# A change to a kernel

A Trainium2 kernel in Tile. Each change is traced through the code before it is run; then its result is given, and at the end why.

## The inputs

From the reference program:

~~~python
D_MODEL = 1024
BATCH = 1
SEQ = 512
DEPTH = 2
N_MIXERS = 4
EPS = 1e-6
Q_BLOCK = 128
D_FF = 4 * D_MODEL
DSA_HEADS = 8
DSA_HEAD_DIM = D_MODEL // DSA_HEADS
IDX_HEADS = 8
IDX_DIM = 64
TOPK_MAX = 256
DSA_IN = 3 * D_MODEL + IDX_HEADS * IDX_DIM + IDX_DIM + IDX_HEADS
CONV_WIDTH = 31
MLA_HEADS = 16
MLA_Q_LORA = 384
MLA_KV_LORA = 256
MLA_NOPE = 64
MLA_ROPE = 32
MLA_V = 64
ROPE_THETA = 10000.0
MLA_IN = MLA_Q_LORA + MLA_KV_LORA + MLA_ROPE
GDN_HEADS = 8
GDN_DK = 128
GDN_DV = 128
GDN_CONV = 4
GDN_CHUNK = 64
GDN_HK = GDN_HEADS * GDN_DK
GDN_HV = GDN_HEADS * GDN_DV
GDN_IN = 2 * GDN_HK + 2 * GDN_HV + 2 * GDN_HEADS
_first_inputs = first_inputs
_narrow_inputs = first_inputs
N_EVEN = (DEPTH + 1) // 2
N_ODD = DEPTH // 2
NORM_EPS = 1e-6
RG_WIDTH = D_MODEL
RG_HEADS = 8
RG_HEAD_DIM = RG_WIDTH // RG_HEADS
RG_CONV = 4
RG_C = 8.0
RG_CONV_LEFT = 2
SC_WIDTH = D_MODEL
SC_CONV = 3
SC_CONV_LEFT = 1
EVEN_IN = 2 * RG_WIDTH + 4 * SC_WIDTH
EVEN_MIX = RG_WIDTH + SC_WIDTH
def setup_inputs(seed=0):
    out = dict(first_inputs(seed))
    for name, value in second_inputs(seed + 1).items():
        if name != "x":
            out[name + "_2"] = value
    return out
def setup_inputs(seed=0):
    import zlib
    import numpy as np
    out = dict(_drawn_inputs(seed))
    spreads = {}
    factors = {'even_norm_post_2': 2.693,
     'rg_conv_b_2': 8.0,
     'rg_gate_b_2': 8.0,
     'odd_norm_post_2': 3.616,
     'gla_norm_g_2': 3.165}
    for name, (base, spread) in spreads.items():
        noise = np.random.default_rng([zlib.crc32(name.encode()), seed]).standard_normal(out[name].shape)
        drawn = base * np.exp(spread * noise) if base else spread * noise
        out[name] = __import__('jax').numpy.asarray(drawn.astype(out[name].dtype))
    for name, factor in factors.items():
        out[name] = (out[name] * factor).astype(out[name].dtype)
    return out
~~~

## The kernel

This version passes the check below. Parts that the changes do not touch are left out, as marked.

~~~python
from contextlib import ExitStack
import concourse.bass as bass
import concourse.tile as tile
from concourse import mybir
from concourse._compat import with_exitstack
F32 = mybir.dt.float32
F32R = mybir.dt.float32r
U32 = mybir.dt.uint32
AF = mybir.ActivationFunctionType
ALU = mybir.AluOpType
PSUM = bass.MemoryType.PSUM
P = 128
NT = 512
KD = 8
EPS = 1e-6
NEG = -1e30
GONE = -3e38
TOPK = 128
TAPS = 31
NF = 64
WIN = 126
STEP = WIN - 30
NDFT = 3 * P + 2 * STEP
XZ = [("x", 0), ("x", 1), ("x", 2)]
# ... lines 25 to 28 left out
VEC = {}
_n = 0
for _name, _w in (
    ("gmix", 16), ("gmlp", 16), ("gfin", 8), ("bpw1", 16), ("bdw", 8),
    ("lng", 8), ("lnb", 8), ("bpw2", 8), ("epre", 8), ("epost", 8), ("rcw", 32), ("rcb", 8),
    ("rgb", 32), ("rlam", 16), ("scw", 24), ("opre", 8), ("opost", 8), ("bgl", 8), ("glg", 2),
    ("ikg", 1), ("ikb", 1), ("wtap", 8 * TAPS),
):
    VEC[_name] = _n
    _n += _w
NVEC = _n
NEED = 16
@with_exitstack
def tile_model(ctx, tc, xT, wall, gwall, vecs, opost, wglr, wdw, dft, out):
    nc = tc.nc
    act, dve, pool, pe = nc.scalar, nc.vector, nc.gpsimd, nc.tensor
    NCH = wall.shape[0]
    ctx.enter_context(tc.manual_schedule())
    const = ctx.enter_context(tc.tile_pool(name="const", bufs=1))
    stage = ctx.enter_context(tc.tile_pool(name="stage", bufs=1))
    ring = ctx.enter_context(tc.tile_pool(name="ring", bufs=1))
    big = ctx.enter_context(tc.tile_pool(name="big", bufs=1))
    ps = ctx.enter_context(tc.tile_pool(name="ps", bufs=1, space=PSUM))
    R = 3
    AHEAD = 4
    RGH, XAB, DCH, HDH, TKH, FIN = 0.7, 6, 2, 1.3, 1.5, 0.8
    PQ = 2
    XCUTS, WCUTS = [(0, 1), (1, 2), (2, 4), (4, 6), (6, 8)], {1: 256, 2: 512, 4: 768, 6: 1024}
    HEAT, NHEAT = 128, 10
    YF = (1, 2)
    YU, YA, YB = (1, 1), (2, 3), (3, 3)
    CUTS = [(dve, 3, 8), (act, 0, 2), (dve, 2, 3)]
    DIRECT, TG = 2, 0.6
    HS = 1
    AT, AV, ATH, ATW = 3, 5, 2, 3
    def psum(tag, name):
        n = {"mm": 3, "a": 2, "b": 2, "c": 1}[tag]
        return ps.tile([P, NT], F32, tag=tag, name=name, bufs=n)
    st = {"split": 0, "dma": 0, "lo": [dve], "own": None, "credit": 0.0, "rot": 0}
    staged, ready = {}, {}
    def dma_to(p):
        while st["dma"] <= min(p, NCH - 1):
            j = st["dma"]
            t = stage.tile([P, 1024], F32, tag="stg", name="stg", bufs=AHEAD)
            nc.sync.dma_start(t, wall[j])
            staged[j] = t
            st["dma"] += 1
    def slot(pool_, n):
        return [pool_.tile([P, 1024], F32R, tag=t, name=t, bufs=n) for t in ("whi", "wlo")]
    def split_to(i):
        while st["split"] <= min(i, NCH - 1):
            c = st["split"]
            dma_to(c + AHEAD - 1)
            src = staged.pop(c)
            own = st["own"](c) if st["own"] else None
            hi, lo = own or slot(ring, R)
            eng = st["lo"][c % len(st["lo"])]
            act.activation(hi, src, AF.Copy)
            eng.tensor_tensor(out=lo, in0=src, in1=hi, op=ALU.subtract)
            ready[c] = (hi, lo)
            st["split"] += 1
    cur = [0]
    def weights(ahead=None):
        i = cur[0]
        cur[0] += 1
        split_to(i + (R - 1 if ahead is None else ahead))
        return ready.pop(i)
    bg = []
    WAIT = 1
    def step(n=1.0):
        if n == "all":
            for g in list(bg):
                try:
                    next(g)
                except StopIteration:
                    bg.remove(g)
            return
        st["credit"] += n
        while st["credit"] >= 1.0 and bg:
            for g in list(bg):
                try:
                    if next(g) == WAIT:
                        continue
                    st["credit"] -= 1.0
                    bg.remove(g)
                    bg.insert(st["rot"], g)
                except StopIteration:
                    bg.remove(g)
                break
            else:
                break
        if not bg:
            st["credit"] = 0.0
    def drain():
        while bg:
            step()
    def mac(o, hi, lo, k, w, xh, xl, first, last, ns=slice(0, NT)):
        pe.matmul(o, lhsT=hi[:, w], rhs=xh[:, k, ns], start=first, stop=False)
        pe.matmul(o, lhsT=hi[:, w], rhs=xl[:, k, ns], start=False, stop=False)
        pe.matmul(o, lhsT=lo[:, w], rhs=xh[:, k, ns], start=False, stop=last)
    def chunk(o, xh, xl, hook=0, wt=None, ks=range(KD), ns=slice(0, NT)):
        hi, lo = wt or weights()
        for k in ks:
            mac(o, hi, lo, k, slice(k * P, (k + 1) * P), xh, xl, k == 0, k == KD - 1, ns)
            if k % 2 and hook:
                step(hook)
    HALVES = [slice(0, 64), slice(64, P)]
    HT = [slice(0, NT // 2), slice(NT // 2, NT)]
    def kouter2(xh, xl, lag, feed, after, tick=lambda: None, finish=None):
# ... lines 138 to 140 left out
        def part(half, k, n):
            hi, lo = wp[k]
            w = slice((n % 2) * 256, (n % 2) * 256 + 256)
            mac(outs[half][n // 2][:, w], hi, lo, k, slice(n * P, (n + 1) * P), xh, xl, k == 0 and n % 2 == 0, k == KD - 1 and n % 2 == 1, HT[half])
        for s in range(KD + lag):
            if s < KD:
                wp[s] = weights(0)
            for half, k in ((0, s), (1, s - lag)):
                if not 0 <= k < KD:
                    continue
                feed(half, k)
# ... lines 152 to 165 left out
    vec = const.tile([P, NVEC], F32, name="vec")
    nc.sync.dma_start(vec[:, :NEED], vecs[:, :NEED])
    def V(name, i=0, n=1):
        o = VEC[name] + i
        return vec[:, o:o + n]
    warm = const.tile([P, 1], F32, name="warm")
    dve.memset(warm, 0.0)
    act.activation(warm, warm, AF.Copy)
    h = big.tile([P, KD, NT], F32, name="h")
    XH = big.tile([P, KD, NT], F32R, name="XH")
    XL = big.tile([P, KD, NT], F32R, name="XL")
    w01 = [stage.tile([P, 1024], F32, tag="stg", name="stg", bufs=AHEAD) for c in range(2)]
    at = 0
# ... lines 179 to 185 left out
    rs = const.tile([P, NT], F32, name="rs")
# ... lines 187 to 191 left out
    ident = const.tile([P, P], F32, name="ident")
    dve.memset(ident, 1.0)
    pool.affine_select(ident, ident, pattern=[[-1, P]], compare_op=ALU.is_equal, fill=0.0, base=0, channel_multiplier=1)
    onesc = const.tile([P, 1], F32, name="onesc")
    dve.memset(onesc, 1.0 / 1024)
    eps = const.tile([P, 1], F32, name="eps")
# ... lines 198 to 200 left out
    rs2 = const.tile([P, NT], F32, name="rs2")
    sacc = const.tile([P, NT], F32, name="sacc")
    sacc2 = const.tile([P, NT], F32, name="sacc2")
    tmp_pool = [None]
    def tmp(name="t"):
        return tmp_pool[0].tile([P, NT], F32, tag="t", name=name, bufs=tmp_pool[1])
    def operand(k, g, ts=slice(0, NT), eng=dve):
        act.activation(XH[:, k, ts], h[:, k, ts], AF.Copy, scale=g)
        if eng is pool:
            t = tmp("hg")
            pool.tensor_scalar(t[:, ts], h[:, k, ts], g, None, op0=ALU.mult)
            pool.tensor_tensor(out=XL[:, k, ts], in0=t[:, ts], in1=XH[:, k, ts], op=ALU.subtract)
        else:
            dve.scalar_tensor_tensor(XL[:, k, ts], h[:, k, ts], g, XH[:, k, ts].bitcast(F32), op0=ALU.mult, op1=ALU.subtract)
    def add_sq(k, src, acc, scale=1.0, eng=pool):
        if k == 0:
            act.activation(acc, src, AF.Square, scale=scale)
        else:
            t = tmp("sq")[:, :src.shape[-1]]
            act.activation(t, src, AF.Square, scale=scale)
            eng.tensor_tensor(out=acc, in0=acc, in1=t, op=ALU.add)
    def prime(func):
        act.activation(warm, warm, func)
    def means(m, acc, col, scale_col, js=range(4)):
        for j in js:
            pe.matmul(m[:, col + j:col + j + 1], lhsT=acc[:, j * P:(j + 1) * P], rhs=scale_col, start=True, stop=True)
    def spread(dst, cols, js=range(4), tag="c"):
        b = psum(tag, "spread")
        for j in js:
            pe.transpose(b[:, j * P:(j + 1) * P], cols[:, j:j + 1].to_broadcast([P, P]), ident)
        s = slice(js[0] * P, (js[-1] + 1) * P)
        act.activation(dst[:, s], b[:, s], AF.Copy)
    def small(name):
        return const.tile([P, 4], F32, tag="small", name=name, bufs=6)
    def rsqrt_cols(dst, src):
        s = small("sd")
        n = src.shape[-1]
        act.activation(s[:, :n], src, AF.Sqrt, bias=eps)
        dve.reciprocal(dst, s[:, :n])
    rc = const.tile([P, 4], F32, name="rc")
    def stats(acc):
        m = psum("c", "mean")
        means(m, acc, 0, onesc)
        rsqrt_cols(rc, m[:, 0:4])
    def new_h(k, g):
        operand(k, g)
        add_sq(k, h[:, k, :], sacc)
    def split(dh, dl, src):
        act.activation(dh, src, AF.Copy)
        dve.tensor_tensor(out=dl, in0=src, in1=dh, op=ALU.subtract)
    with ExitStack() as d1:
        dp = d1.enter_context(tc.tile_pool(name="dsa", bufs=1))
        tmp_pool[:] = [dp, 5]
        kT = dp.tile([P, 8, NT], F32, name="kT")
        vS = dp.tile([P, 4, 1024], F32, name="vS")
        mb = [dp.tile([P, (j + 1) * P], F32, name=f"mb{j}") for j in range(4)]
        rT = dp.tile([P, 4], F32, name="rT")
        wiT = dp.tile([P, 4, 8], F32, name="wiT")
        ones64 = dp.tile([64, 64], F32, name="ones64")
# ... lines 260 to 263 left out
        at = 0
# ... lines 265 to 272 left out
        cur[0] = st["split"] = 2
        d2 = ExitStack()
        pre = d2.enter_context(tc.tile_pool(name="pre", bufs=1))
        qi = pre.tile([P, 8, NT], F32R, name="qi")
        qf = pre.tile([P, 4, NT], F32, name="qf")
        score = [None] + [pre.tile([P, (j + 1) * P], F32, name=f"score{j}") for j in range(1, 4)]
        work = [None] + [pre.tile([P, (j + 1) * P], F32, name=f"work{j}") for j in range(1, 4)]
        kiH = pre.tile([P, NT], F32R, name="kiH")
        kiL = pre.tile([P, NT], F32R, name="kiL")
        m8 = pre.tile([P, 8], F32, name="m8")
        kw = pre.tile([P, NT], F32, name="kw")
# ... lines 284 to 301 left out
        def qsplit(m):
            for i, (a, b) in enumerate((HALVES, HALVES[::-1])):
                act.activation(qi[a, 2 * m + i, :], qf[a, m, :], AF.Copy)
                dve.tensor_tensor(out=qi[b, 2 * m + i, :], in0=qf[a, m, :], in1=qi[a, 2 * m + i, :].bitcast(F32), op=ALU.subtract)
# ... lines 306 to 368 left out
        bg.extend(index(j) for j in range(1, 4))
# ... lines 370 to 392 left out
        ap = d1.enter_context(tc.tile_pool(name="att", bufs=1))
        OH = ap.tile([P, KD, NT], F32R, name="OH")
        OL = ap.tile([P, KD, NT], F32R, name="OL")
        sc = 128 ** -0.5
        heads = []
        def attend():
# ... lines 399 to 401 left out
            def logits(u):
# ... lines 403 to 407 left out
                mx = ap.tile([P, 1], F32, tag="mx", name="mx", bufs=4)
                dve.tensor_tensor_reduce(lm[:, :w], l[:, :w], mb[j], 1.0, GONE, op0=ALU.add, op1=ALU.max, accum_out=mx)
                nm = ap.tile([P, 1], F32, tag="nm", name="nm", bufs=4)
                dve.tensor_scalar(nm, mx, -sc, None, op0=ALU.mult)
                pr = ap.tile([P, NT], F32, tag="pr", name="pr", bufs=AT + 1)
                sm = ap.tile([P, 1], F32, tag="sm", name="sm", bufs=4)
                act.activation(pr[:, :w], lm[:, :w], AF.Exp, scale=sc, bias=nm, accum_out=sm)
                ri = ap.tile([P, 1], F32, tag="ri", name="ri", bufs=4)
# ... lines 416 to 418 left out
            def transp(u):
                hd, j = u
                pr = live[u]
                t = psum("b", "pT")
                for s in range(j + 1):
                    pe.transpose(t[:, s * P:(s + 1) * P], pr[:, s * P:(s + 1) * P], ident)
                pt = ap.tile([P, NT], F32, tag="pt", name="pt", bufs=AV - AT + 1)
                act.activation(pt[:, :(j + 1) * P], t[:, :(j + 1) * P], AF.Copy)
                live[u] = pt
            def pv(u):
                hd, j = u
                pt = live.pop(u)
                if j == 1:
                    onow[hd] = psum("c", "o")
                    pv((hd, 0))
                o = onow[hd]
                for s in range(j + 1):
                    pe.matmul(o[:, j * P:(j + 1) * P], lhsT=vS[:, s, hd * P:(hd + 1) * P], rhs=pt[:, s * P:(s + 1) * P], start=s == 0, stop=s == j)
                if j == 3:
                    split(OH[:, hd, :], OL[:, hd, :], o)
                    heads.append(hd)
# ... lines 440 to 452 left out
        for m in range(8):
            o = psum("mm", "q")
            chunk(o, XH, XL, hook=ATH if m else 0)
            q = dp.tile([P, NT], F32, tag="q", name="q", bufs=3)
# ... lines 457 to 460 left out
        def need(k):
            while k not in heads:
                step()
# ... lines 464 to 489 left out
    def mlp(after, halves=False):
        with ExitStack() as e:
            mp = e.enter_context(tc.tile_pool(name="mlp", bufs=1))
            tmp_pool[:] = [mp, 8]
            UH = mp.tile([P, KD, NT], F32R, name="UH")
            UL = mp.tile([P, KD, NT], F32R, name="UL")
            acc = mp.tile([P, KD, NT], F32, name="acc")
            ones = mp.tile([P, P], F32R, name="ones")
            sh = mp.tile([P, NT], F32R, name="sh")
            sl = mp.tile([P, NT], F32R, name="sl")
# ... lines 500 to 545 left out
    with ExitStack() as e:
        cp = e.enter_context(tc.tile_pool(name="conv", bufs=1))
        tmp_pool[:] = [cp, 6]
        y = cp.tile([P, KD, NT], F32, name="y")
        cd = cp.tile([P, NDFT], F32, name="cd")
# ... lines 551 to 557 left out
        WC = DIRECT * P
        Wf = [cp.tile([P, 1024 - WC], F32, name=f"Wf{i}") for i in range(2)]
        sS = cp.tile([P, NT], F32, name="sS")
        E1 = cp.tile([P, NT], F32, name="E1")
        dsum = sacc2
        ones128 = cp.tile([P, P], F32, name="ones128")
        pool.memset(ones128, 1.0 / P)
        ud = [cp.tile([P, TAPS - 1 + NT], F32, name=f"ud{m}") for m in range(DIRECT)]
        for t in ud:
            pool.memset(t[:, 0:TAPS - 1], 0.0)
        def first():
# ... lines 569 to 575 left out
            for i in range(2):
# ... lines 577 to 581 left out
                yield
        def centre(m, ts, last=False):
            ym = y[:, m, ts]
            dve.tensor_tensor(out=ym, in0=ym, in1=sS[:, ts], op=ALU.subtract)
            eng = dve if last else pool
            if m == DIRECT:
                act.activation(dsum[:, ts], ym, AF.Copy)
                act.activation(sacc[:, ts], ym, AF.Square)
            else:
                eng.tensor_tensor(out=dsum[:, ts], in0=dsum[:, ts], in1=ym, op=ALU.add)
                t = tmp("sq")
                act.activation(t[:, ts], ym, AF.Square)
                eng.tensor_tensor(out=sacc[:, ts], in0=sacc[:, ts], in1=t[:, ts], op=ALU.add)
        def conv(m, u, half, lag=0):
# ... lines 596 to 598 left out
            NW = 3 * P
# ... lines 600 to 602 left out
            uT = cp.tile([WIN, NW], F32, tag="uT", name="uT", bufs=2)
# ... lines 604 to 610 left out
            for i in range(2):
                q = cp.tile([P, NW], F32, tag="pq", name="pq", bufs=4)
# ... lines 613 to 659 left out
        def gate_half(m, o, ts=slice(0, NT)):
            w = ts.stop - ts.start
            t2 = tmp("t2")
            dve.tensor_tensor(out=t2[:, :w], in0=o[:, :w], in1=rs[:, ts], op=ALU.mult)
            sg = tmp("sg")
            act.activation(sg[:, :w], t2[:, :w], AF.Sigmoid, bias=V("bpw1", 8 + m))
            sgs[m] = sg
        def lin_half(m, o, ts=slice(0, NT), half=None):
# ... lines 668 to 670 left out
            if not half and m >= DIRECT:
                ud.append(cp.tile([P, TAPS - 1 + NT], F32, tag="u", name="u", bufs=4))
# ... lines 673 to 679 left out
        rc2 = cp.tile([P, 4], F32, name="rc2")
# ... lines 681 to 718 left out
        PACE = (2, 1)
        norms = [norm(0), norm(1)]
        def ln_a(m, ts):
            ym = y[:, m, ts]
            dve.tensor_tensor(out=ym, in0=ym, in1=rs2[:, ts], op=ALU.mult)
            dve.tensor_tensor(out=ym, in0=ym, in1=E1[:, ts], op=ALU.subtract)
        def ln_b(m, ts):
            ym = y[:, m, ts]
            z = tmp("z")
            sg = tmp("sg")
            act.activation(sg[:, ts], ym, AF.Sigmoid, scale=V("lng", m), bias=V("lnb", m))
            act.activation(z[:, ts], ym, AF.Identity, scale=V("lng", m), bias=V("lnb", m))
            zz[m] = (z, sg)
        def ln_c(m, ts):
            z, sg = zz[m]
            dve.tensor_tensor(out=z[:, ts], in0=z[:, ts], in1=sg[:, ts], op=ALU.mult)
        def ln_d(m, ts):
            z, sg = zz.pop(m)
            act.activation(XH[:, m, ts], z[:, ts], AF.Copy)
            eng = pool if m % 2 else dve
            eng.tensor_tensor(out=XL[:, m, ts], in0=z[:, ts], in1=XH[:, m, ts], op=ALU.subtract)
        sgs = {}
        st["lo"] = [pool]
        for c in range(10):
# ... lines 743 to 751 left out
            if c >= 2:
                while wait:
                    f, mm, oo = wait.pop(0)
                    f(mm, oo)
# ... lines 756 to 773 left out
        def advance(half, k):
            while fed[half] <= min(k + 2, KD - 1):
                if half in started:
                    next(norms[half], None)
                else:
                    step("all")
        outs = [None, None]
        def finish(half, n, o):
            for q in (n - 1, n):
                w = slice((q % 2) * 256, (q % 2) * 256 + 256)
                hn = h[:, q, HT[half]]
                dve.scalar_tensor_tensor(hn, o[:, w], V("bpw2", q), hn, op0=ALU.add, op1=ALU.add)
                operand(q, V("gmlp", 8 + q), HT[half], dve if q % 2 else pool)
        def after(half, k, outs):
            if (half, k) == (0, 0):
                split_to(c0 + 16 + 7)
            elif (half, k) == (1, 0):
                st["own"] = None
                st["lo"] = [dve]
            elif half and k in (5, 6):
                split_to(c0 + 16 + 3 + k)
        kouter2(XH, XL, 5, advance, after, lambda: step("all"), finish)
    gfe = const.tile([P, 8], F32, name="gfe")
    dve.tensor_tensor(out=gfe, in0=V("gfin", 0, 8), in1=V("epre", 0, 8), op=ALU.mult)
    def after_last(m):
        operand(m, gfe[:, m:m + 1])
        add_sq(m, h[:, m, :], sacc)
        add_sq(m, h[:, m, :], sacc2, scale=V("gfin", m))
    mlp(after_last, True)
    with ExitStack() as e:
        ep = e.enter_context(tc.tile_pool(name="even", bufs=1))
        tmp_pool[:] = [ep, 6]
        sz = ep.tile([P, KD, NT], F32, name="sz")
        yb = ep.tile([P, KD, NT], F32, name="yb")
        rq = ep.tile([P, NT], F32, name="rq")
        cx = ep.tile([P, 16], F32, name="cx")
        ncx = ep.tile([P, 16], F32, name="ncx")
        e2 = ExitStack()
        gp = e2.enter_context(tc.tile_pool(name="rg", bufs=1))
        def softplus_neg():
            lam = V("rlam", 0, 16)
            al = gp.tile([P, 16], F32, name="al")
            act.activation(al, lam, AF.Abs)
            ex = gp.tile([P, 16], F32, name="ex")
            act.activation(ex, al, AF.Exp, scale=-1.0)
            de = gp.tile([P, 16], F32, name="de")
            dve.tensor_scalar(de, ex, 2.0, None, op0=ALU.add)
            dve.reciprocal(de, de)
            s = gp.tile([P, 16], F32, name="s1")
            dve.tensor_tensor(out=s, in0=ex, in1=de, op=ALU.mult)
            s2 = gp.tile([P, 16], F32, name="s2")
            dve.tensor_tensor(out=s2, in0=s, in1=s, op=ALU.mult)
            pl = gp.tile([P, 16], F32, name="pl")
# ... lines 827 to 831 left out
            mn = gp.tile([P, 16], F32, name="mn")
# ... lines 833 to 836 left out
        def comb_a():
            m = psum("c", "mean")
            means(m, sacc, 0, onesc)
            means(m, sacc2, 4, onesc)
            rsqrt_cols(rc, m[:, 0:4])
            t, r2 = small("t"), small("r2")
            dve.tensor_tensor(out=t, in0=rc, in1=rc, op=ALU.mult)
            dve.tensor_tensor(out=t, in0=m[:, 4:8], in1=t, op=ALU.mult)
            rsqrt_cols(r2, t)
            dve.tensor_tensor(out=r2, in0=r2, in1=rc, op=ALU.mult)
            comb["r2"] = r2
        comb = {}
        def comb_b():
            spread(rs2, comb["r2"])
            spread(rs, rc, tag="b")
            pool.tensor_tensor(out=rq, in0=rs2, in1=rs2, op=ALU.mult)
        xas, zas, gw = {}, set(), {}
        def gate_split():
            t = gw.pop("st")
            wh = gp.tile([P, 1024], F32R, tag="gwh", name="gwh", bufs=1)
            wl = gp.tile([P, 1024], F32R, tag="gwl", name="gwl", bufs=1)
            act.activation(wh, t, AF.Copy)
            pool.tensor_tensor(out=wl, in0=t, in1=wh, op=ALU.subtract)
            gw["w"] = (wh, wl)
        def gate_load(g):
            t = gp.tile([P, 1024], F32, tag="gst", name="gst", bufs=1)
            nc.sync.dma_start(t, gwall[g])
            gw["st"] = t
        def rg(m):
# ... lines 866 to 868 left out
            u = gp.tile([P, NT], F32, tag="ua", name="ua", bufs=2)
# ... lines 870 to 874 left out
            uh = gp.tile([P, NT], F32R, tag="uah", name="uah", bufs=2)
            ul = gp.tile([P, NT], F32R, tag="ual", name="ual", bufs=2)
# ... lines 877 to 881 left out
            for d in range(2):
                for g in range(2):
# ... lines 884 to 889 left out
                    s = gp.tile([P, NT], F32, tag="ri", name="ri", bufs=5)
# ... lines 891 to 903 left out
            for d in range(2):
                t = gp.tile([P, NT], F32, tag="th", name="th", bufs=2)
# ... lines 906 to 909 left out
            for d in range(2):
                a = gp.tile([P, NT], F32, tag="aa", name="aa", bufs=2)
# ... lines 912 to 916 left out
            for d in range(2):
                act.activation(th[d], th[d], AF.Sqrt)
                dve.tensor_tensor(out=th[d], in0=si[d, 1], in1=th[d], op=ALU.mult)
                hh = gp.tile([P, NT], F32, tag="hh", name="hh", bufs=2)
# ... lines 921 to 946 left out
        def put_xa(m, o):
            xa = gp.tile([P, NT + 3], F32, tag="xa", name="xa", bufs=XAB)
            pool.memset(xa[:, 0:2], 0.0)
            pool.memset(xa[:, NT + 2:], 0.0)
            dve.tensor_tensor(out=xa[:, 2:NT + 2], in0=o, in1=rs2, op=ALU.mult)
            xas[m] = xa
            bg.append(rg(m))
        def do_za(m):
            o = psum("mm" if m else "a", "za")
            chunk(o, XH, XL, hook=RGH)
            dve.tensor_tensor(out=sz[:, m, :], in0=o, in1=rs2, op=ALU.mult)
            zas.add(m)
        for kind, m in XZ:
            (do_xa if kind == "x" else do_za)(m)
        for m in range(8):
# ... lines 962 to 969 left out
            cpad = ep.tile([P, NT + 2], F32, tag="cpad", name="cpad", bufs=2)
# ... lines 971 to 985 left out
            def to_x(n):
                for _, k in zip(range(n), early):
                    split(XH[:, k, :], XL[:, k, :], yb[:, k, :])
# ... lines 989 to 1002 left out
        for m in range(8):
# ... lines 1004 to 1006 left out
            if m == 1:
                drain()
                e2.close()
                wp2 = e.enter_context(tc.tile_pool(name="wo2", bufs=1))
                fp = e.enter_context(tc.tile_pool(name="wo", bufs=1))
                BH = fp.tile([P, KD, NT], F32R, name="BH")
                BL = fp.tile([P, KD, NT], F32R, name="BL")
# ... lines 1014 to 1016 left out
        def add_a(m, o, ts):
            a = acc[:, m, ts]
            dve.tensor_tensor(out=a, in0=o, in1=a, op=ALU.add)
            add_sq(m, a, sacc[:, ts], eng=dve if m == 7 else pool)
# ... lines 1021 to 1031 left out
        def norm_a(half):
            js = range(2 * half, 2 * half + 2)
            mt = psum("b", "mean")
            means(mt, sacc, 0, onesc, js)
            rsqrt_cols(rc[:, js[0]:js[1] + 1], mt[:, js[0]:js[1] + 1])
        def norm_b(half):
            spread(rs, rc, range(2 * half, 2 * half + 2), "b")
        def next_x(m, ts):
            t = tmp("yn")
            dve.scalar_tensor_tensor(t[:, ts], acc[:, m, ts], V("epost", m), rs[:, ts], op0=ALU.mult, op1=ALU.mult)
            dve.tensor_tensor(out=h[:, m, ts], in0=h[:, m, ts], in1=t[:, ts], op=ALU.add)
        def next_op(m, ts):
            operand(m, V("opre", m), ts)
            add_sq(m, h[:, m, ts], sacc[:, ts])
        fed = [0, 0]
        def feed(half, k):
            while fed[half] <= min(k + 1, KD - 1):
                i = fed[half]
                if i == 0:
                    next_x(0, HT[half])
                if i + 1 < KD:
                    next_x(i + 1, HT[half])
                next_op(i, HT[half])
                fed[half] += 1
# ... lines 1056 to 1073 left out
        def after(half, k, outs):
# ... lines 1075 to 1084 left out
            if half and k == KD - 2:
# ... lines 1086 to 1088 left out
                odd["op"] = eo.enter_context(tc.tile_pool(name="odd", bufs=1))
                odd["e2"] = ExitStack()
                odd["gp"] = odd["e2"].enter_context(tc.tile_pool(name="gla", bufs=1))
                odd["qs"] = [ExitStack(), ExitStack()]
                for i in (1, 0):
                    qp = odd["qs"][i].enter_context(tc.tile_pool(name=f"qk{i}", bufs=1, side="right"))
                    odd[i] = [qp.tile([P, 4, NT], F32, name=f"{n}{i}") for n in ("qk", "qkb")]
                raw(0, outs)
        tk = []
        def tick():
            tk.append(1)
            if len(tk) == 7:
                feed(0, 2)
                feed(0, 3)
                norm_b(1)
                feed(1, 0)
        def raw(half, outs):
            for q in range(4):
                dst = odd[q % 2][0][:, 2 * (q // 2):2 * (q // 2) + 2, HT[half]]
                src = outs[half][q].rearrange("p (a b) -> p a b", a=2)
                if q % 2:
                    dve.tensor_copy(dst, src)
                else:
                    act.activation(dst, src, AF.Copy)
        raw(1, kouter2(XH, XL, 3, feed, after, tick))
    with eo as e:
        op, e2, gp = odd["op"], odd["e2"], odd["gp"]
        tmp_pool[:] = [op, 6]
        vS = gp.tile([P, 4, 1024], F32, name="vS2")
        def qkt(hd, back, key):
            return odd[hd // 2][back][:, 2 * key + hd % 2, :]
        lrT = sacc2
        rT = gp.tile([P, 4], F32, name="rT2")
        e3 = ExitStack()
        dec = e3.enter_context(tc.tile_pool(name="dec", bufs=1))
        wgf = dec.tile([P, 2, NT], F32, name="wgf")
        nc.sync.dma_start(wgf, wglr)
        rst = rs2
        pool.memset(rst, 1.0)
        pool.memset(rst.rearrange("p (a b) -> p a b", a=4)[:, :, 0:1], 0.0)
        mk = []
        Sm = []
        for d in range(2):
            mf = gp.tile([P, P], F32, name=f"mf{d}")
            pool.memset(mf, 1.0)
            s = 1 if d == 0 else -1
            pool.affine_select(mf, mf, pattern=[[s, P]], compare_op=ALU.is_ge, fill=0.0, base=0, channel_multiplier=-s)
            mk.append(mf.bitcast(U32)[:, None, :].to_broadcast([P, 4, P]))
            t = gp.tile([P, 4, P], F32, name=f"Sm{d}")
            pool.memset(t, 0.0)
            Sm.append(t)
        ones256 = gp.tile([P, 1], F32, name="ones256")
        pool.memset(ones256, 1.0 / 256)
        lro = psum("mm", "lr")
        hi, lo = weights()
        for k in range(KD):
            ks = slice(k * P, (k + 1) * P)
            if k:
                pe.matmul(lro[0:96], lhsT=hi[:, k * P:k * P + 96], rhs=XL[:, k, :], start=False, stop=False)
            pe.matmul(lro, lhsT=hi[:, ks], rhs=XH[:, k, :], start=k == 0, stop=k == KD - 1)
            if not k:
                pe.matmul(lro[0:96], lhsT=hi[:, 0:96], rhs=XL[:, k, :], start=False, stop=False)
        wg = dec.tile([P, 2, NT], F32R, name="wg")
        act.activation(wg, wgf, AF.Copy)
        dve.tensor_tensor(out=wg[64:96], in0=wgf[64:96], in1=wg[64:96].bitcast(F32), op=ALU.subtract)
        stats(sacc)
        act.activation(rT, rc, AF.Copy)
        GA = 1.0 / 16
        E = {}
        gam = {}
        qs = 128 ** -0.5
        lrs = dec.tile([P, NT], F32R, name="lrs")
        nb = dec.tile([P, 8], F32, name="nb")
        pool.tensor_scalar(nb, V("bgl", 0, 8), -1.0, None, op0=ALU.mult)
        la, ex = {}, {}
        def decays():
            spread(rs, rc)
            dve.tensor_tensor(out=lrT, in0=lro, in1=rs, op=ALU.mult)
            act.activation(lrs, lrT, AF.Copy)
            dve.tensor_tensor(out=lrs[32:64], in0=lrT[32:64], in1=lrs[32:64].bitcast(F32), op=ALU.subtract)
            for hd in range(4):
                for key in range(2):
                    t = qkt(hd, 0, key)
                    pool.tensor_tensor(out=t, in0=t, in1=rs, op=ALU.mult)
            yield
            yield
            both = [(hd, d) for hd in range(4) for d in (1, 0)]
            for hd, d in both:
                z = psum("b", "z")
                pe.matmul(z, lhsT=wg[:, d, hd * P:(hd + 1) * P], rhs=lrs, start=True, stop=True)
                b = V("bgl", d * 4 + hd)
                az = dec.tile([P, NT], F32, name=f"ex{hd}{d}")
                t = dec.tile([P, NT], F32, name=f"la{hd}{d}")
                dve.tensor_scalar(t, z, b, 0.0, op0=ALU.add, op1=ALU.min)
                dve.scalar_tensor_tensor(az, t, 2.0, z, op0=ALU.mult, op1=ALU.subtract)
                act.activation(az, az, AF.Exp, bias=nb[:, d * 4 + hd:d * 4 + hd + 1])
                la[hd, d], ex[hd, d] = t, az
                yield
            for hd, d in both:
                c, l = ex[hd, d], la[hd, d]
                act.activation(c, c, AF.Ln, bias=1.0)
                dve.tensor_tensor(out=l, in0=l, in1=c, op=ALU.subtract)
                if d == 0:
                    dve.tensor_tensor_scan(c, rst, l, 0.0, op0=ALU.mult, op1=ALU.add)
                else:
                    dve.tensor_tensor_scan(c[:, ::-1], rst, l[:, ::-1], 0.0, op0=ALU.mult, op1=ALU.add)
                C4 = c.rearrange("p (a b) -> p a b", a=4)
                mid = C4[:, :, 63:64] if d == 0 else C4[:, :, 64:65]
                tot = C4[:, :, 127:128] if d == 0 else C4[:, :, 0:1]
                gm = gp.tile([P, 4], F32, name=f"gm{hd}{d}")
                dve.tensor_tensor(out=gm, in0=tot[:, :, 0], in1=mid[:, :, 0], op=ALU.subtract)
                if d == 0:
                    dve.tensor_tensor(out=gm[:, 0:3], in0=gm[:, 0:3], in1=mid[:, 1:4, 0], op=ALU.add)
                else:
                    dve.tensor_tensor(out=gm[:, 1:4], in0=gm[:, 1:4], in1=mid[:, 0:3, 0], op=ALU.add)
                gam[hd, d] = gm
                dve.tensor_tensor(out=l.rearrange("p (a b) -> p a b", a=4), in0=C4, in1=mid.to_broadcast([P, 4, P]), op=ALU.subtract)
                yield
            for hd, d in both:
                c, l = ex[hd, d], la[hd, d]
                dst = qkt(hd, d, 0), qkt(hd, d, 1)
                act.activation(gam[hd, d], gam[hd, d], AF.Exp, scale=GA)
                act.activation(c, l, AF.Exp, scale=GA)
                act.activation(l, l, AF.Exp, scale=-GA)
                dve.scalar_tensor_tensor(dst[0], qkt(hd, 0, 0), qs, c, op0=ALU.mult, op1=ALU.mult)
                pool.tensor_tensor(out=dst[1], in0=qkt(hd, 0, 1), in1=l, op=ALU.mult)
                E[hd, d] = dst
                yield
        def head(hd):
            while len(live) == 2:
                yield WAIT
            live.append(hd)
            U = {}
            for d in range(2):
                qt, kt = E[hd, d]
                s = psum("b", "gsc")
                for p in range(4):
                    pp = slice(p * P, (p + 1) * P)
                    pe.matmul(s[:, pp], lhsT=kt[:, pp], rhs=qt[:, pp], start=True, stop=True)
                dve.copy_predicated(Sm[d], mk[d], s.rearrange("p (a b) -> p a b", a=4))
            Sc = hp.tile([P, 4, P], F32, tag="Sc", name="Sc", bufs=2)
            pool.tensor_tensor(out=Sc, in0=Sm[0], in1=Sm[1], op=ALU.add)
            yield
            while kb:
                yield WAIT
            kb.append(hd)
            order = [list(range(3)), list(range(3, 0, -1))]
            kts = []
            for d in range(2):
# ... lines 1238 to 1242 left out
                k_ = hp.tile([P, NT], F32, tag="kTs", name="kTs", bufs=3)
# ... lines 1244 to 1248 left out
            Z = [None, None]
            for i in range(3):
# ... lines 1251 to 1254 left out
                for d in range(2):
# ... lines 1256 to 1258 left out
                    zt = hp.tile([P, 256], F32, tag="Z", name="Z", bufs=4)
# ... lines 1260 to 1265 left out
                    ut = hp.tile([P, 256], F32, tag="U", name="U", bufs=12)
# ... lines 1267 to 1305 left out
            yield
            while 2 * hd + 1 not in sr:
                yield WAIT
            on = []
# ... lines 1310 to 1324 left out
        live = []
        sr = {}
        bg.append(decays())
        st["lo"] = [pool]
        for g in range(2):
            acc = [psum(t, f"v{i}") for i, t in enumerate(("mm", "b", "b", "c") if g else ("mm", "mm", "a", "a"))]
            for c in range(4):
                hi, lo = weights()
                for kk in range(2):
# ... lines 1334 to 1336 left out
                    for t in range(4):
                        xs = slice(t * P, (t + 1) * P)
                        pe.matmul(acc[t], lhsT=XH[:, k, xs], rhs=wh, start=k == 0, stop=False)
                        pe.matmul(acc[t], lhsT=XH[:, k, xs], rhs=wl, start=False, stop=False)
                        pe.matmul(acc[t], lhsT=XL[:, k, xs], rhs=wh, start=False, stop=k == KD - 1)
                    step(DCH)
            for t in range(4):
                dst = vS[:, t, g * 512:(g + 1) * 512]
                if t % 2:
                    dve.tensor_scalar(dst, acc[t], rT[:, t:t + 1], None, op0=ALU.mult)
                else:
                    act.activation(dst, acc[t], AF.Copy, scale=rT[:, t:t + 1])
        drain()
        st["lo"] = [dve]
        e3.close()
        e4 = ExitStack()
        hp = e4.enter_context(tc.tile_pool(name="heads", bufs=1))
        bg.extend(head(i) for i in range(4))
        st["rot"] = 1
        ready_k = []
        free_k = [-1]
        def tosplit():
            for m in range(8):
                while m not in done or free_k[0] < m:
                    yield WAIT
                split(XH[:, m, :], XL[:, m, :], sr[m])
                ready_k.append(m)
                yield
        def turn(m):
            t = psum("mm", "hT")
            for b in range(4):
                bs = slice(b * P, (b + 1) * P)
                pe.transpose(t[:, bs], h[:, m, bs], ident)
            act.activation(h[:, m, :], t, AF.Copy)
        for m in range(8):
# ... lines 1372 to 1383 left out
            sg = hp.tile([P, NT], F32, tag="sr", name="sr", bufs=8)
# ... lines 1385 to 1392 left out
        def mac_t(o, wt, k, t, n=slice(0, NT)):
            hi, lo = wt
            w = slice((k % 2) * NT + n.start, (k % 2) * NT + n.stop)
            xs = slice(t * P, (t + 1) * P)
            pe.matmul(o, lhsT=XH[:, k, xs], rhs=hi[:, w], start=k == 0, stop=False)
            pe.matmul(o, lhsT=XH[:, k, xs], rhs=lo[:, w], start=False, stop=False)
            pe.matmul(o, lhsT=XL[:, k, xs], rhs=hi[:, w], start=False, stop=k == KD - 1)
# ... lines 1400 to 1403 left out
        for k in range(KD - 2):
            while k not in ready_k:
                step()
            if k == 1:
# ... lines 1408 to 1410 left out
                lp = odd["qs"][0].enter_context(tc.tile_pool(name="late", bufs=1, side="right"))
# ... lines 1412 to 1431 left out
        yp = e2.enter_context(tc.tile_pool(name="yout", bufs=1))
        yo = yp.tile([P, 4, 1024], F32, name="yo")
        junk = yp.tile([P, NT], F32, name="junk")
        ssq = yp.tile([P, 4, 4], F32, name="ssq")
        def evac(t, i, o, c0, c1):
            act.activation(junk[:, :c1 - c0], o, AF.Square, accum_out=ssq[:, t, i:i + 1])
            dve.tensor_tensor(out=yo[:, t, c0:c1], in0=o, in1=gob[c0 // NT][:, c0 % NT:c0 % NT + c1 - c0], op=ALU.mult)
        def partial(t, i):
            s = ssq[:, t, :]
            if i:
                dve.scalar_tensor_tensor(s[:, 0:1], s[:, i:i + 1], 1.0 / 1024, s[:, 0:1], op0=ALU.mult, op1=ALU.add)
            else:
                dve.tensor_scalar(s[:, 0:1], s[:, 0:1], 1.0 / 1024, EPS, op0=ALU.mult, op1=ALU.add)
# ... lines 1445 to 1458 left out
        both = [(dve, 4, 8), (dve, 0, 4)]
# ... lines 1460 to 1486 left out
def _dft():
    import numpy as np
    f = np.arange(NF)
    ang = lambda j: 2.0 * np.pi * ((np.asarray(j)[:, None] * f[None, :]) % WIN) / WIN
    t = np.zeros((P, NDFT), np.float64)
    s = ang(np.arange(WIN))
    t[:WIN, 0:P] = np.concatenate([np.cos(s), -np.sin(s)], axis=1)
    j = ang(np.arange(TAPS))
    t[:TAPS, P:2 * P] = np.concatenate([np.cos(j)] * 2, axis=1)
    t[:TAPS, 2 * P:3 * P] = np.concatenate([np.sin(j)] * 2, axis=1)
    c = np.where((f == 0) | (f == NF - 1), 1.0, 2.0)[:, None] / WIN
    i = ang(np.arange(STEP)).T
    t[:, 3 * P:3 * P + STEP] = np.concatenate([c * np.cos(i), -c * np.sin(i)])
    t[:, 3 * P + STEP:] = np.concatenate([-c * np.sin(i), -c * np.cos(i)])
    return t.astype(np.float32)
def _layout(a):
# ... lines 1503 to 1505 left out
    def cols(w, c0, c1):
        for c in range(c0, c1, P):
            chunks.append(w[:, c:c + P].reshape(KD, P, P).transpose(1, 0, 2).reshape(P, 1024))
    def rows(w, c0, c1):
        for c in range(c0, c1, 512):
            for k in range(0, KD, 2):
                chunks.append(w[k * P:(k + 2) * P, c:c + 512].reshape(2, P, 512).transpose(1, 0, 2).reshape(P, 1024))
    def mlp(i):
        w1, w2 = f("mlp_w1")[i], f("mlp_w2")[i]
        for g in range(4):
            cols(w1, g * 1024, (g + 1) * 1024)
            cols(w2[g * 1024:(g + 1) * 1024], 0, 1024)
# ... lines 1518 to 1525 left out
    def krows(w):
        for k in range(KD):
            chunks.append(w[k * P:(k + 1) * P, :1024])
# ... lines 1529 to 1553 left out
    wall = np.ascontiguousarray(np.stack(chunks))
    vec = np.zeros((P, NVEC), np.float32)
    def put(name, v):
        v = np.asarray(v).reshape(-1, P).T
        vec[:, VEC[name]:VEC[name] + v.shape[1]] = v
# ... lines 1559 to 1567 left out
    put("epost", f("even_norm_post_2")[0])
    put("rcw", f("rg_conv_w_2")[0].reshape(4, KD, P).transpose(1, 0, 2))
    put("rcb", f("rg_conv_b_2")[0])
    put("rgb", f("rg_gate_b_2")[0].transpose(2, 0, 1, 3))
    put("rlam", f("rg_lambda_2")[0].reshape(2, KD, P).transpose(1, 0, 2))
    put("scw", f("sc_conv_w_2")[0].reshape(3, KD, P).transpose(1, 0, 2))
    put("opre", f("odd_norm_pre_2")[0])
    put("opost", f("odd_norm_post_2")[0])
    put("bgl", f("gla_b_gate_2")[0])
    put("glg", f("gla_norm_g_2")[0])
    vec[0:64, VEC["ikg"]] = f("dsa_idx_k_g")[0]
    vec[0:64, VEC["ikb"]] = f("dsa_idx_k_b")[0]
    put("wtap", f("conv_w_dw")[0].reshape(TAPS, KD, P).transpose(1, 0, 2))
    x = f("x")[0]
    gw = f("rg_gate_w_2")[0]
    wg = np.zeros((4, 2, 16, 2, 512), np.float32)
    for d in range(2):
        wg[:, d, :, d] = f("gla_w_gate_lr_2")[0][d]
    wg = wg.reshape(P, 2, 512)
    return {
        "xT": np.ascontiguousarray(x.T.reshape(KD, P, NT).transpose(1, 0, 2)),
        "wall": wall,
        "gwall": np.ascontiguousarray(np.stack([gw[:, :, 2 * g:2 * g + 2].transpose(3, 2, 0, 1, 4).reshape(P, 1024) for g in range(4)])),
        "vecs": vec,
        "opost": np.ascontiguousarray(np.broadcast_to(f("odd_norm_post_2")[0].reshape(1, 1024), (P, 1024))),
        "wdw": np.ascontiguousarray(f("conv_w_dw")[0]),
        "dft": _dft(),
        "wglr": wg,
    }
def kernel(**inputs):
    import numpy as _np
    import concourse.bacc as _bacc
    import concourse.tile as _tile
    from concourse import mybir as _mybir
    from concourse.bass_utils import run_bass_kernel_spmd as _run
    arrays = _layout(inputs)
    nc = _bacc.Bacc("TRN2", target_bir_lowering=False, num_devices=1)
    args = {n: nc.dram_tensor(n, a.shape, _mybir.dt.from_np(a.dtype), kind="ExternalInput").ap() for n, a in arrays.items()}
    args["out"] = nc.dram_tensor("out", (P, 4, 1024), F32, kind="ExternalOutput").ap()
    with _tile.TileContext(nc) as tc:
        tile_model(tc, **args)
    r = _run(nc, [arrays], core_ids=[0])
    y = r.results[0]["out"]
    return _np.ascontiguousarray(y.transpose(1, 0, 2)).reshape(1, NT, KD * P)
~~~

## The check

Each version is built for the chip and then run in the instruction-level simulator with its race detector on. The run must end, and the outputs must be finite and agree with the reference within bounds. A version can fail by a data race, a semaphore race, a deadlock, NaN or inf, wrong values, a read of memory that it has not written, or a refusal by the build. The simulator fills memory that was never written with NaN and refuses most reads of bytes that still belong to an earlier tile. Tile gives a tile its slot at its first write; tiles of one tag take their slots in the order in which the code first writes them, while other ready work may be reordered; a deadlock over slots is found when the kernel is built. The race detector takes semaphore waits and drains, with what follows from them, as order. Queue order serves between TensorE's matmuls and transposes, except in the row-tile case below; on another engine it does not order a compute instruction's write after an earlier compute instruction's read, whatever the distance. It also counts as data races, when nothing orders them, two engines on one PSUM bank and 32-partition quadrant, reads included; two matmuls from different row tiles of one tiling mode into one bank and quadrant; and two Pool instructions in which different Q7 cores both read or both write the same 16 partitions, the cores being counted from each operand's start partition. A wait on an engine's compute instruction covers its earlier compute instructions. Most reads of SBUF or PSUM bytes last written under another tensor's name are refused, padding included.

## Change 1, to the kernel above

~~~diff
--- before.py
+++ after.py
@@ -39,7 +39,7 @@
 NVEC = _n
 NEED = 16
 @with_exitstack
-def tile_model(ctx, tc, xT, wall, gwall, vecs, opost, wglr, wdw, dft, out):
+def tile_model(ctx, tc, xT, wall, gwall, vecs, opost, wglr, bglr, wdw, dft, out):
     nc = tc.nc
     act, dve, pool, pe = nc.scalar, nc.vector, nc.gpsimd, nc.tensor
     NCH = wall.shape[0]
@@ -114,14 +114,17 @@
                     bg.insert(st["rot"], g)
                 except StopIteration:
                     bg.remove(g)
+                    import sys; print("END", g.__name__, "chunk", cur[0], file=sys.stderr)
                 break
             else:
                 break
         if not bg:
             st["credit"] = 0.0
     def drain():
+        n=0
         while bg:
-            step()
+            step(); n+=1
+        import sys; print("DRAIN at chunk",cur[0],"steps",n,file=sys.stderr)
     def mac(o, hi, lo, k, w, xh, xl, first, last, ns=slice(0, NT)):
         pe.matmul(o, lhsT=hi[:, w], rhs=xh[:, k, ns], start=first, stop=False)
         pe.matmul(o, lhsT=hi[:, w], rhs=xl[:, k, ns], start=False, stop=False)
@@ -1121,12 +1124,14 @@
         rT = gp.tile([P, 4], F32, name="rT2")
         e3 = ExitStack()
         dec = e3.enter_context(tc.tile_pool(name="dec", bufs=1))
-        wgf = dec.tile([P, 2, NT], F32, name="wgf")
-        nc.sync.dma_start(wgf, wglr)
-        rst = rs2
-        pool.memset(rst, 1.0)
-        pool.memset(rst.rearrange("p (a b) -> p a b", a=4)[:, :, 0:1], 0.0)
+        wgf = [dec.tile([P, NT], F32, tag="ex", name="ex", bufs=8) for d in range(2)]
+        for d in range(2):
+            nc.sync.dma_start(wgf[d], wglr[:, d, :])
+        bgf = rs2
+        nc.sync.dma_start(bgf, bglr)
         mk = []
+        cum = []
+        MID, END = (63, 64), (127, 0)
         Sm = []
         for d in range(2):
             mf = gp.tile([P, P], F32, name=f"mf{d}")
@@ -1134,6 +1139,11 @@
             s = 1 if d == 0 else -1
             pool.affine_select(mf, mf, pattern=[[s, P]], compare_op=ALU.is_ge, fill=0.0, base=0, channel_multiplier=-s)
             mk.append(mf.bitcast(U32)[:, None, :].to_broadcast([P, 4, P]))
+            t = dec.tile([P, P], F32, name=f"cum{d}")
+            c = mf[:, MID[d]:MID[d] + 1]
+            pool.tensor_tensor(out=t, in0=mf, in1=c.to_broadcast([P, P]), op=ALU.subtract)
+            pool.tensor_copy(t[:, MID[d]:MID[d] + 1], c)
+            cum.append(t)
             t = gp.tile([P, 4, P], F32, name=f"Sm{d}")
             pool.memset(t, 0.0)
             Sm.append(t)
@@ -1149,8 +1159,15 @@
             if not k:
                 pe.matmul(lro[0:96], lhsT=hi[:, 0:96], rhs=XL[:, k, :], start=False, stop=False)
         wg = dec.tile([P, 2, NT], F32R, name="wg")
-        act.activation(wg, wgf, AF.Copy)
-        dve.tensor_tensor(out=wg[64:96], in0=wgf[64:96], in1=wg[64:96].bitcast(F32), op=ALU.subtract)
+        for d in range(2):
+            act.activation(wg[:, d, :], wgf[d], AF.Copy)
+            dve.tensor_tensor(out=wg[64:96, d, :], in0=wgf[d][64:96], in1=wg[64:96, d, :].bitcast(F32), op=ALU.subtract)
+        bgr = dec.tile([P, NT], F32R, name="bgr")
+        act.activation(bgr, bgf, AF.Copy)
+        for a in (32, 96):
+            dve.tensor_tensor(out=bgr[a:a + 32], in0=bgf[a:a + 32], in1=bgr[a:a + 32].bitcast(F32), op=ALU.subtract)
+        one = dec.tile([P, P], F32R, name="one")
+        act.activation(one, onesc.to_broadcast([P, P]), AF.Copy, scale=1024.0)
         stats(sacc)
         act.activation(rT, rc, AF.Copy)
         GA = 1.0 / 16
@@ -1158,8 +1175,6 @@
         gam = {}
         qs = 128 ** -0.5
         lrs = dec.tile([P, NT], F32R, name="lrs")
-        nb = dec.tile([P, 8], F32, name="nb")
-        pool.tensor_scalar(nb, V("bgl", 0, 8), -1.0, None, op0=ALU.mult)
         la, ex = {}, {}
         def decays():
             spread(rs, rc)
@@ -1172,48 +1187,47 @@
                     pool.tensor_tensor(out=t, in0=t, in1=rs, op=ALU.mult)
             yield
             yield
-            both = [(hd, d) for hd in range(4) for d in (1, 0)]
-            for hd, d in both:
+            tiles = [(t, d) for t in range(4) for d in (1, 0)]
+            for t, d in tiles:
                 z = psum("b", "z")
-                pe.matmul(z, lhsT=wg[:, d, hd * P:(hd + 1) * P], rhs=lrs, start=True, stop=True)
-                b = V("bgl", d * 4 + hd)
-                az = dec.tile([P, NT], F32, name=f"ex{hd}{d}")
-                t = dec.tile([P, NT], F32, name=f"la{hd}{d}")
-                dve.tensor_scalar(t, z, b, 0.0, op0=ALU.add, op1=ALU.min)
-                dve.scalar_tensor_tensor(az, t, 2.0, z, op0=ALU.mult, op1=ALU.subtract)
-                act.activation(az, az, AF.Exp, bias=nb[:, d * 4 + hd:d * 4 + hd + 1])
-                la[hd, d], ex[hd, d] = t, az
-                yield
-            for hd, d in both:
-                c, l = ex[hd, d], la[hd, d]
-                act.activation(c, c, AF.Ln, bias=1.0)
-                dve.tensor_tensor(out=l, in0=l, in1=c, op=ALU.subtract)
-                if d == 0:
-                    dve.tensor_tensor_scan(c, rst, l, 0.0, op0=ALU.mult, op1=ALU.add)
-                else:
-                    dve.tensor_tensor_scan(c[:, ::-1], rst, l[:, ::-1], 0.0, op0=ALU.mult, op1=ALU.add)
-                C4 = c.rearrange("p (a b) -> p a b", a=4)
-                mid = C4[:, :, 63:64] if d == 0 else C4[:, :, 64:65]
-                tot = C4[:, :, 127:128] if d == 0 else C4[:, :, 0:1]
-                gm = gp.tile([P, 4], F32, name=f"gm{hd}{d}")
-                dve.tensor_tensor(out=gm, in0=tot[:, :, 0], in1=mid[:, :, 0], op=ALU.subtract)
-                if d == 0:
-                    dve.tensor_tensor(out=gm[:, 0:3], in0=gm[:, 0:3], in1=mid[:, 1:4, 0], op=ALU.add)
-                else:
-                    dve.tensor_tensor(out=gm[:, 1:4], in0=gm[:, 1:4], in1=mid[:, 0:3, 0], op=ALU.add)
-                gam[hd, d] = gm
-                dve.tensor_tensor(out=l.rearrange("p (a b) -> p a b", a=4), in0=C4, in1=mid.to_broadcast([P, 4, P]), op=ALU.subtract)
-                yield
-            for hd, d in both:
-                c, l = ex[hd, d], la[hd, d]
-                dst = qkt(hd, d, 0), qkt(hd, d, 1)
-                act.activation(gam[hd, d], gam[hd, d], AF.Exp, scale=GA)
-                act.activation(c, l, AF.Exp, scale=GA)
-                act.activation(l, l, AF.Exp, scale=-GA)
-                dve.scalar_tensor_tensor(dst[0], qkt(hd, 0, 0), qs, c, op0=ALU.mult, op1=ALU.mult)
-                pool.tensor_tensor(out=dst[1], in0=qkt(hd, 0, 1), in1=l, op=ALU.mult)
-                E[hd, d] = dst
-                yield
+                pe.matmul(z, lhsT=lrs[:, t * P:(t + 1) * P], rhs=wg[:, d, :], start=True, stop=False)
+                pe.matmul(z, lhsT=one[HALVES[d], :], rhs=bgr[HALVES[d], :], start=False, stop=True)
+                az = dec.tile([P, NT], F32, tag="ex", name="ex", bufs=8)
+                l = dec.tile([P, NT], F32, name=f"la{t}{d}")
+                act.activation(az, z, AF.Abs)
+                dve.tensor_scalar(l, z, -1.0, 0.0, op0=ALU.mult, op1=ALU.max)
+                act.activation(az, az, AF.Exp, scale=-1.0)
+                la[t, d], ex[t, d] = l, az
+                yield
+            for i, (t, d) in enumerate(tiles):
+                act.activation(ex[t, d], ex[t, d], AF.Ln, bias=1.0)
+                dve.tensor_tensor(out=la[t, d], in0=la[t, d], in1=ex[t, d], op=ALU.add)
+                if i % 2:
+                    yield
+            for hd in range(4):
+                for d in (1, 0):
+                    c = psum("a", "cum")
+                    for t in range(4):
+                        pe.matmul(c[:, t * P:(t + 1) * P], lhsT=la[t, d][:, hd * P:(hd + 1) * P], rhs=cum[d], start=True, stop=True)
+                    C4 = c.rearrange("p (a b) -> p a b", a=4)
+                    mid, end = slice(MID[d], MID[d] + 1), slice(END[d], END[d] + 1)
+                    here, there = (slice(0, 3), slice(1, 4))[::1 if d == 0 else -1]
+                    gm = gp.tile([P, 4], F32, name=f"gm{hd}{d}")
+                    act.activation(gm, C4[:, :, end].rearrange("p a b -> p (a b)"), AF.Copy)
+                    dve.tensor_tensor(out=gm[:, here], in0=gm[:, here], in1=C4[:, there, MID[d]], op=ALU.add)
+                    gam[hd, d] = gm
+                    eq = dec.tile([P, NT], F32, tag="ex", name="ex", bufs=8)
+                    ek = dec.tile([P, NT], F32, tag="ex", name="ex", bufs=8)
+                    act.activation(eq, c, AF.Exp, scale=-GA)
+                    act.activation(ek, c, AF.Exp, scale=GA)
+                    act.activation(gm, gm, AF.Exp, scale=-GA)
+                    dve.memset(eq.rearrange("p (a b) -> p a b", a=4)[:, :, mid], 1.0)
+                    pool.memset(ek.rearrange("p (a b) -> p a b", a=4)[:, :, mid], 1.0)
+                    dst = qkt(hd, d, 0), qkt(hd, d, 1)
+                    dve.scalar_tensor_tensor(dst[0], qkt(hd, 0, 0), qs, eq, op0=ALU.mult, op1=ALU.mult)
+                    pool.tensor_tensor(out=dst[1], in0=qkt(hd, 0, 1), in1=ek, op=ALU.mult)
+                    E[hd, d] = dst
+                    yield
         def head(hd):
             while len(live) == 2:
                 yield WAIT
@@ -1325,7 +1339,6 @@
         live = []
         sr = {}
         bg.append(decays())
-        st["lo"] = [pool]
         for g in range(2):
             acc = [psum(t, f"v{i}") for i, t in enumerate(("mm", "b", "b", "c") if g else ("mm", "mm", "a", "a"))]
             for c in range(4):
@@ -1584,6 +1597,9 @@
     for d in range(2):
         wg[:, d, :, d] = f("gla_w_gate_lr_2")[0][d]
     wg = wg.reshape(P, 2, 512)
+    bg = np.zeros((2, 2, 32, 512), np.float32)
+    bg[:, :, 0] = f("gla_b_gate_2")[0].reshape(2, 1, 512)
+    bg = bg.reshape(P, 512)
     return {
         "xT": np.ascontiguousarray(x.T.reshape(KD, P, NT).transpose(1, 0, 2)),
         "wall": wall,
@@ -1593,6 +1609,7 @@
         "wdw": np.ascontiguousarray(f("conv_w_dw")[0]),
         "dft": _dft(),
         "wglr": wg,
+        "bglr": bg,
     }
 def kernel(**inputs):
     import numpy as _np
~~~

### Trace

**Step 1. The hunks in order.**
- `tile_model` takes a new DRAM argument `bglr`.
- `step` and `drain` gain prints to stderr and a counter.
- `wgf` becomes two [P, NT] tiles of tag "ex" (8 slots). `rst` goes, and `rs2` is filled by DMA as `bgf`.
- New `cum{d}` [P, P] F32 matrices come from `mf`. `wg` is built per direction, and `bgr` and `one` (F32R) are new. `nb` goes.
- `decays` now puts tokens on partitions: z in PSUM tag "b", then Abs/Exp/Ln. Four matmuls per (hd, d) go into `psum("a", "cum")`, followed by Exp.
- `st["lo"] = [pool]` is dropped before the v loop.
- `_layout` adds `bglr` (P, 512).

**Step 2. Prints.** `g.__name__` exists on a generator, and `sys` is imported just before its use. The control flow is the same, so no instruction changes.

**Step 3. Bias rows.** `bg` has shape (2, 2, 32, 512), so its partition is 64·d + 32·part + row, with row 0 filled. `bgr` takes the rounded copy everywhere. Partitions 32..63 and 96..127 are then overwritten with `bgf - bgr`, the remainder. `one` is onesc·1024 = 1. With `HALVES[d]`, K = 64 rows give hi + lo of the bias for direction d. The DMA writes all of `rs2` under its own name before the copy reads it. The values are right.

**Step 4. z.** `lhsT=lrs[:, t*P:(t+1)*P]`, `rhs=wg[:, d, :]` gives [128 tokens, 512 channels], one bank. The second matmul has `start=False` on the same bank. Is this a row-tile race? The first matmul uses all 128 rows and the second 64 rows, so they are not two row tiles of one mode. A slot of "b" returns two tiles later, with the same d, after ACT and DVE have read it. No race shows here.

**Step 5. Arithmetic.** `l` = max(-z, 0), plus Ln(1 + exp(-|z|)), is softplus(-z), the negative of the old log-sigmoid. For d = 0, `mf[k, i]` is 1 where k ≤ i. So `cum` column i gives C_i − C_63, and column 63 itself gives C_63. For d = 1, k ≥ i with mid 64 and end 0. `gm` is the end column plus the neighbouring chunk's mid: here 0:3 and there 1:4, swapped for d = 1. Scales −GA for q and GA for k match the sign change. The mid columns of `eq` and `ek` become 1.0, which is exp(0). The formulas agree with the removed ones.

**Step 6. Slots of "ex".** The writes are wgf0, wgf1 and az0..az7, ten in 8 slots. az6 and az7 take the wgf slots, whose last reads (building `wg`) are earlier. `eq` and `ek` of the first pair take the slots of az0 and az1, last read by the Ln loop. Later pairs wait on older products already written in the code. This ring closes. Space in `dec` does not grow: 4 KiB of `wgf` leaves, and 1 + 2 + 0.5 KiB arrive.

**Step 7. Operands.** The `cum` matmuls are F32 with F32. The add into `gm` has one PSUM input. Pool touches only SBUF (`mf`, `t`, `ek`). All are legal.

**Step 8. When does `cum` first ask for a slot of "a"?** `psum` gives "a" 2 slots. For g = 0, `acc` uses `("mm", "mm", "a", "a")`, so acc[2] and acc[3] hold both from c = 0 until the evacuation after the c loop. `step(DCH)` with DCH = 2 runs once per kk: 2·4 = 8 calls, 16 credits. The generator is appended just before; the earlier `drain()` left the credit at 0, and no other producer is visible in the printed lines between. The resumptions are:
- #1 ends at the first bare yield and #2 at the second.
- #3 to #10 are the eight z tiles.
- #11 to #14 are the Ln pairs (`if i % 2: yield`).
- #15 is cum for hd 0, d 1, and #16 is cum for hd 0, d 0.

Calls 1 to 7 cover #1 to #14. Call 8, after k = 7 of g = 0, runs #15 and #16.

**Step 9. What stands in the queues there?** The accumulation matmuls are all written by call 8. The evacuation, `act.activation(dst, acc[t], AF.Copy, ...)` for t = 2 and the DVE op for t = 3, comes after the c loop, hence after call 8. So in code order:
- PE: the first cum matmul needs a slot of "a", which frees only when ACT has read acc[2] or DVE has read acc[3].
- ACT: `act.activation(gm, C4...)` and the Exps on `c`, waiting for that cum matmul, then the evacuation of acc[2].
- DVE: `gm` add, memset and product, all waiting on the same chain, then the evacuation of acc[3].

PE waits on ACT or DVE, and each of those waits on PE. The Trainium skill's PSUM page says the ScalarE and VectorE queues are strict FIFO, so an evacuation behind a blocked instruction cannot pass it.

**Step 10. Could the builder lift the evacuation ahead?** The evacuation of acc[2] does not depend on cum, so a free scheduler could issue it earlier. The kernel enters `tc.manual_schedule()`, and its pacing by `step`, bare yields and lags is written for the order of the code. If that order is kept, the cycle is real. The printed lines do not define `manual_schedule`, so this remains the one uncertainty. The removed code used no "a" tile in `decays`; its z tiles in "b" ended at #10, before g = 1 takes "b". The old version therefore had no such overlap.

**Step 11. Remaining places.** In g = 1, `acc` uses mm, b, b, c, so #17 to #22 find "a" free of accumulators. Dropping `st["lo"] = [pool]` only leaves the weight split on its earlier engine. `rs2` is not needed as a reset mask, since the scans are gone. The left-out parts of `head` are unchanged and receive the same `gam` and `E`.

**Step 12. Weighing.** The arithmetic, the operands and the "ex" ring hold. The fault met first is the request for a third "a" tile at #15 while acc[2] and acc[3] still await evacuations written later on the same engines. In code order that is a slot cycle, found at build. The forecast is a deadlock, with a pass left possible if the scheduler moves the evacuations ahead.

Verdict before the run: it deadlocks (chance of passing: 23 in 100).

### Result

The version deadlocked.

~~~text
DeadlockException: Deadlock detected!
Tile stg_12945 (needed by I-12946, InstDMACopy from kernel.py::73) is waiting for a slot of tag 'stg' (without tag= or offset=, a tile's tag is its name) of pool 'stage' (bufs=4); all of that tag's slots are held by stg_12651, stg_12713, stg_12767, stg_12847.
Tile cum_12805 (needed by I-12806, InstMatmult from kernel.py::1211) is waiting for a slot of tag 'a' of pool 'ps' (bufs=2); all of that tag's slots are held by v2_12586, v3_12587.
If the tiles on a line above must be live at the same time, raise bufs= for their tag or give some of them another tag.
  line 1624, in kernel: with _tile.TileContext(nc) as tc:
~~~

## Trying a fix

Steps 8 and 9 found this: `cum_12805`, the request for `a` at resumption 15, faces `v2_12586` and `v3_12587`, whose evacuations stand later in code. The `stg_12945` line is the load stalled behind it. The repair tried here moves the first `cum` request past group 0.

~~~diff
--- before.py
+++ after.py
@@ -1200,9 +1200,8 @@
                 la[t, d], ex[t, d] = l, az
                 yield
-            for i, (t, d) in enumerate(tiles):
+            for t, d in tiles:
                 act.activation(ex[t, d], ex[t, d], AF.Ln, bias=1.0)
                 dve.tensor_tensor(out=la[t, d], in0=la[t, d], in1=ex[t, d], op=ALU.add)
-                if i % 2:
-                    yield
+                yield
             for hd in range(4):
                 for d in (1, 0):
~~~

The Ln steps now take resumptions 11 to 18, and `cum` takes 19 to 26. Group 0 still ends at 16, so its evacuations of both `a` tiles stand before the first `cum` matmul, while group 1 leaves `a` free. Its own 16 resumptions reach 32, enough to finish. No tile or byte is added. What remains is a hidden fault in the new arithmetic or left-out code, neither of which the stopped build has tested. Chance of passing: 82 in 100.

The patched version passed the check.

The run confirms that the first `cum` request now comes late enough; the patched version was not run on a chip. The patch cures the fault and gives up the overlap of two `cum` tiles with the end of group 0, and the last two Ln steps move to group 1. It protects by a count: resumption 19 against 16 credits, so a larger `DCH` could bring the cycle back.

## Why change 1 failed

What decides the case is the order of the code on each engine: `v2` and `v3` hold both slots of `a`, and their evacuations stand behind instructions that wait for `cum`. A request that finds every slot of its tag held must therefore not stand ahead of the instructions that free one on the queues that it blocks. That `manual_schedule` keeps each engine's order is likely, from the result. Before the change `decays` took nothing from tag `a`.

On a chip. The build stops while the instructions are being ordered, so no program exists and nothing reaches a chip.

The trace in hindsight. The forecast was right. Steps 8 and 9 decided it, and their counts hold. Step 10's doubt, whether the builder lifts the evacuations ahead, rested on the unprinted `manual_schedule`; the result settles that it did not. The trace did not foresee the stalled `stg` slots. Its claims on values and on the "ex" ring fit the patched version, which keeps those lines and passes.

To carry over. When a background generator gains a PSUM tile of a tag whose slots foreground accumulators can all hold, count its resumptions against the `step` calls. Where the request can come before the accumulators' evacuations in the code, check that neither an evacuation nor anything it needs stands in a queue behind an instruction that waits for the new tile.
